# A change to a kernel

A Trainium2 kernel in raw Bass. Each change is traced through the code before it is run; then its result is given, and at the end why.

## The inputs

From the reference program:

~~~python
D_MODEL = 1024
BATCH = 1
SEQ = 256
DEPTH = 2
CHUNK = 64
N_MIXERS = 3
ROPE_THETA = 500000.0
EPS = 1e-6
NEG = -1e30
SWA_HEADS = 16
SWA_KV_HEADS = 2
SWA_HEAD_DIM = 64
SWA_WINDOW = 128
SWA_WINDOW_CHUNKS = SWA_WINDOW // CHUNK
SWA_ROT_DIM = SWA_HEAD_DIM // 4
SWA_QKV_DIM = (SWA_HEADS + 2 * SWA_KV_HEADS) * SWA_HEAD_DIM
SSM_D_INNER = 2 * D_MODEL
SSM_HEAD_DIM = 64
SSM_HEADS = SSM_D_INNER // SSM_HEAD_DIM
SSM_GROUPS = 8
SSM_STATE = 128
SSM_CONV = 4
SSM_BLOCK = CHUNK
SSM_CONV_DIM = SSM_D_INNER + 2 * SSM_GROUPS * SSM_STATE
SSM_IN_DIM = SSM_D_INNER + SSM_CONV_DIM + SSM_HEADS
MLA_HEADS = 16
MLA_Q_RANK = 768
MLA_KV_RANK = 256
MLA_NOPE_DIM = 64
MLA_ROPE_DIM = 32
MLA_V_DIM = 64
MLA_Q_BLOCK = 128
MLA_DOWN_DIM = MLA_Q_RANK + MLA_KV_RANK + MLA_ROPE_DIM
D_FF = 3584
N_EXPERTS = 8
TOP_K = 2
kernel_name = 'hybrid_swa_ssd_mla_moe_trunk'
~~~

The reference program's inputs, by name, type and shape:

~~~text
x: float32 [1, 256, 1024]
positions: int32 [1, 256]
ln_mix: float32 [2, 1024]
ln_ffn: float32 [2, 1024]
ln_final: float32 [1024]
swa_w_qkv: float32 [1, 1024, 1280]
swa_b_qkv: float32 [1, 1280]
swa_sinks: float32 [1, 16]
swa_w_o: float32 [1, 1024, 1024]
ssm_w_in: float32 [1, 1024, 6176]
ssm_conv_w: float32 [1, 4, 4096]
ssm_conv_b: float32 [1, 4096]
ssm_dt_bias: float32 [1, 32]
ssm_a_log: float32 [1, 32]
ssm_d: float32 [1, 32]
ssm_norm: float32 [1, 2048]
ssm_w_out: float32 [1, 2048, 1024]
mla_w_down: float32 [0, 1024, 1056]
mla_q_norm: float32 [0, 768]
mla_kv_norm: float32 [0, 256]
mla_w_uq: float32 [0, 768, 1536]
mla_w_ukv: float32 [0, 256, 2048]
mla_w_o: float32 [0, 1024, 1024]
ffn_w_gu: float32 [1, 1024, 7168]
ffn_w_down: float32 [1, 3584, 1024]
moe_w_router: float32 [1, 1024, 8]
moe_w_gu: float32 [1, 8, 1024, 7168]
moe_w_down: float32 [1, 8, 3584, 1024]
~~~

## The kernel

This version passes the check below. Parts that the changes do not touch are left out, as marked.

~~~python
import math
from contextlib import ExitStack
import numpy as np
import concourse.bass as bass
from concourse import mybir
ALU = mybir.AluOpType
ACT = mybir.ActivationFunctionType
F32 = mybir.dt.float32
F32R = mybir.dt.float32r
I32 = mybir.dt.int32
BF16 = mybir.dt.bfloat16
AXX = mybir.AxisListType.X
AXXY = mybir.AxisListType.XY
P = 128
T = 256
TT = T // P
# ... lines 17 to 20 left out
HEADS, KV, HD = 16, 2, 64
PAIRS = HEADS // 2
QKV = (HEADS + 2 * KV) * HD
ROT = HD // 4
NF = ROT // 2
# ... lines 26 to 36 left out
CONV = 4
CT = (DI + 2 * G * N) // P
E = 8
# ... lines 40 to 47 left out
def build(nc, x, positions, ln_mix, ln_ffn, ln_final, swa_w_qkv, swa_b_qkv, swa_sinks, swa_w_o,
# ... lines 49 to 56 left out
    with ctx:
# ... lines 58 to 81 left out
        QKV0, WO0, FGU0 = 0, 6, 10
# ... lines 83 to 94 left out
        _, decay_mov, decay_stat, after, ident_r = phase(
            w_hi_again=((SPLIT, SLOT), F32R), decay_mov=((TT, REP, P), F32R), decay_stat=((2, 3, P), F32R),
            after=((P,), F32R), ident_r=((P,), F32R))
# ... lines 98 to 101 left out
        chunk_used = sem("chunk_used")
# ... lines 103 to 116 left out
        invf = sb("invf", [P, NF])
        vT = sb("vT", [P, P])
        cwT = sb("cwT", [P, CONV, CT])
        sinks_in = sb("sinks_in", [P, HEADS])
        sinks = sb("sinks", [P, HEADS])
# ... lines 122 to 126 left out
        pos_i = sb("pos_i", [P, TT], I32)
        st = sb("st", [P, 5, 8])
        trig = sb("trig", [P, 4, TT, 2 * NF])
        column = trig[:].rearrange("p a t f -> p (a t f)")
        sm = sb("sm", [P, TT, 4, HEADS])
        dts = sb("dts", [P, 12, 2 * SH])
        rt = sb("rt", [P, 16, TT * E])
# ... lines 134 to 139 left out
        slots = sb("slots", [P, 2, TT])
        slots_i = sb("slots_i", [P, 2, TT], I32)
        last_i = sb("last_i", [P, 1], I32)
        xg_rows = nc.dram_tensor("xg_rows", (2 * E + 2, P, D), F32).ap()
        y_rows = nc.dram_tensor("y_rows", (2 * E, P, D), F32).ap()
        qkv, kd, qT, kT, vmid, prob, pT, oT_hi, bias_q1, mask_pair = phase(
            qkv=((TT, QKV), F32), kd=((TT, KV, 2, HD), F32), qT=((PAIRS, T), F32), kT=((KV, T), F32),
            vmid=((KV * HD,), F32), prob=((TT, HEADS, P), F32), pT=((HEADS, P), F32),
            oT_hi=((PAIRS, T), F32R), bias_q1=((512,), F32), mask_pair=((2 * CH,), BF16))
        oT_lo, = phase(oT_lo=((PAIRS, T), F32R))
# ... lines 150 to 160 stand in the diff
        z, _, acc, Xdt, arg, yg_T, sq_acc, XC_last, U = phase(
            z=((G, TT, 256), F32), under_yT_lo=((KI, T), F32), acc=((4, T), F32),
            Xdt=((TT, REP * 64), F32), arg=((3, REP, P), F32), yg_T=((2, T), F32),
            sq_acc=((2, T), F32), XC_last=((4, T), F32), U=((4, T + 3), F32))
        XC = [xs[:, 0].rearrange("p (a b) -> p a b", b=T), xs[:, 1].rearrange("p (a b) -> p a b", b=T), XC_last]
        yT_hi, yT_lo = phase(yT_hi=((KI, T), F32R), yT_lo=((KI, T), F32R))
        skip = rt[:, 10]
        m_sg, m_hh, m_hT_hi, m_hT_lo, xgT_hi, xgT_lo, xg, yg, gain_row, cmp8 = phase(
            m_sg=((2, 512), F32), m_hh=((2, 512), F32), m_hT_hi=((KF, P), F32R), m_hT_lo=((KF, P), F32R),
            xgT_hi=((KD, P), F32R), xgT_lo=((KD, P), F32R), xg=((D,), F32), yg=((D,), F32),
# ... lines 171 to 175 left out
        bank = [ctx.enter_context(nc.psum_tensor(f"bank{i}", [P, 512], F32)) for i in range(8)]
# ... lines 177 to 194 left out
        pos_loaded, vec_loaded, bc_loaded, bias_loaded, dtw_loaded = map(
            sem, ("pos_loaded", "vec_loaded", "bc_loaded", "bias_loaded", "dtw_loaded"))
        const_ready, vec_T, vec_sb = map(sem, ("const_ready", "vec_T", "vec_sb"))
        sq_done, var_done, sqrt_done, xs_done, xT_mm, hT_done, h_done = map(
            sem, ("sq_done", "var_done", "sqrt_done", "xs_done", "xT_mm", "hT_done", "h_done"))
        angle_done, trig_done, qkv_mm, qkv_sb, rope_done, qkT_mm, qkT_sb, s_mm, sm_sub, sm_exp = map(
            sem, ("angle_done", "trig_done", "qkv_mm", "qkv_sb", "rope_done", "qkT_mm", "qkT_sb", "s_mm",
                  "sm_sub", "sm_exp"))
        p_ready, pT_mm, pT_sb, o_mm, o_sb, wo_mm = map(
            sem, ("p_ready", "pT_mm", "pT_sb", "o_mm", "o_sb", "wo_mm"))
# ... lines 205 to 224 left out
            sem, ("rows_ready", "rows_sent", "xg_loaded", "xg_T", "xg_hi", "xg_lo"))
        m_silu, m_h, m_T, m_This, m_Tsb, m_y, m_ysb, y_stored, y_got_in = map(
            sem, ("m_silu", "m_h", "m_T", "m_This", "m_Tsb", "m_y", "m_ysb", "y_stored", "y_got_in"))
        y_free, zeros_ready, rows_cleared = map(sem, ("y_free", "zeros_ready", "rows_cleared"))
        out_ready, out_stored = map(sem, ("out_ready", "out_stored"))
        ffn_gain_loaded, gain_loaded = map(sem, ("ffn_gain_loaded", "gain_loaded"))
        hT_his, hT_los, o_los, f_This, c_yThi = map(sem, ("hT_his", "hT_los", "o_los", "f_This", "c_yThi"))
        block = ctx.enter_context(nc.Block())
        @block.sync
# ... lines 234 to 239 stand in the diff
                    width = sum(p[3] for p in pieces)
                    dst = ring[:, n % RING, 0:k * width].rearrange("p (k n) -> p k n", n=width)
                    sp.dma_start(dst[:, :, a:a + w], src).then_inc(slot_loaded[n % RING], 16)
            def experts_chunks(at, e, a, b):
                for c in range(a, b):
                    sp.wait_ge(lo_ready, at * LAYER_CHUNKS + (MOE0 + c - RING + 1))
                    if c < 4 * NJ:
                        k0, k, a, n = gu_chunk(c)
                        src = block_of(moe_w_gu[0, e], k0, k, a, n)
# ... lines 249 to 252 left out
                    sp.dma_start(dst, src).then_inc(slot_loaded[c % RING], 16)
            experts_chunks(0, 0, 0, RING)
            sp.wait_ge(r_passes, 1)
            last = sp.value_load(last_i[0:1, 0:1], min_val=E - 1, max_val=2 * E - 1)
            with sp.Fori(0, last, E) as first:
                with sp.Fori(0, E - 1) as e:
# ... lines 259 to 262 left out
            for t in range(TT):
                sp.wait_ge(out_ready, t + 1)
                sp.dma_start(out[0, t * P:(t + 1) * P], xs[:, t]).then_inc(out_stored, 16)
            sp.wait_ge(out_stored, 16 * TT)
        @block.gpsimd
        def _(pool_e):
# ... lines 269 to 279 left out
            for i in range(NF):
                pool_e.memset(invf[:, i:i + 1], float(np.float32(THETA ** (-2.0 * i / ROT))))
# ... lines 282 to 291 left out
            pool_e.memset(root_table[:], 0.0).then_inc(const_ready, 1)
# ... lines 293 to 334 left out
                for t in range(TT):
                    pool_e.indirect_dma_start(xs[:, t], None, y_rows.rearrange("i p d -> (i p) d"),
                                              bass.IndirectOffsetOnAxis(slots_i[:, i, t:t + 1], 0)
                                              ).then_inc(y_got_in, 16)
        @block.scalar
        def _(act):
            for t, loaded in enumerate((x0_loaded, x1_loaded)):
                act.dma_start(h[:, t], x[0, t * P:(t + 1) * P]).then_inc(loaded, 16)
            for a, src in ((0, ln_ffn), (16, ssm_norm), (32, ssm_conv_b)):
# ... lines 344 to 352 stand in the diff
                load_roots(q)
                for t in range(TT):
                    act.wait_ge(ready, counts[t])
                    act.activation(xs[:, t, :], h[:, t, :], ACT.Square,
                                   accum_out=st[:, q, t:t + 1]).then_inc(sq_done, 1)
                act.wait_ge(var_done, q + 1)
                act.activation(st[:, q, 4:6], st[:, q, 2:4], ACT.Sqrt).then_inc(sqrt_done, 1)
            split = [0]
            def ahead(n):
                while split[0] <= min(n, MOE0 - 1):
                    m = split[0]
                    act.wait_ge(slot_loaded[m % RING], loads_until(m))
                    if m >= SPLIT:
                        act.wait_ge(chunk_used, m - SPLIT + 1)
                    w = sum(p[3] * p[1] for p in stream[m])
                    act.activation(w_hi[:, m % SPLIT, 0:w], ring[:, m % RING, 0:w], ACT.Copy).then_inc(hi_ready, 1)
                    split[0] += 1
# ... lines 370 to 379 left out
            act.wait_ge(const_ready, 1)
# ... lines 381 to 394 left out
            act.activation(trig[:, 3], trig[:, 2], ACT.Sin).then_inc(trig_done, 1)
            act.activation(root_table[:, 7:8], ones[:, 7:8], ACT.Exp)
            ahead(6)
            def heads_T(part):
                if part == 0:
                    act.wait_ge(qkT_mm, 1)
                    act.activation(kT.rearrange("p a (t n) -> p t a n", t=TT),
                                   bank[0][:].rearrange("p (t a n) -> p t a n", t=TT, a=KV), ACT.Copy).then_inc(qkT_sb, 1)
                for t in range(TT):
                    act.wait_ge(qkT_mm, 2 + 2 * part + t)
                    act.activation(qT[:, 4 * part:4 * part + 4, t * P:(t + 1) * P],
                                   bank[6 + t][:].rearrange("p (a b) -> p a b", b=P), ACT.Copy).then_inc(qkT_sb, 1)
            def exponentials(part, t):
                act.wait_ge(sm_sub, 2 * part + t + 1)
                act.activation(of_part(t, 2, part), of_part(t, 2, part), ACT.Exp)
                for p in range(2):
                    for i in range(4):
                        s = p * PAIRS + 4 * part + i
                        ins = act.activation(prob[:, t, s], bank[S_BANKS[part, t][p]][:, i * P:(i + 1) * P], ACT.Exp,
                                             scale=HD ** -0.5, bias=sm[:, t, 1, s:s + 1],
                                             accum_out=sm[:, t, 3, s:s + 1])
                ins.then_inc(sm_exp, 1)
            def weights_T(part, t):
                if part == 1:
                    act.wait_ge(o_mm, t + 1)
                for p in range(2):
                    act.wait_ge(pT_mm, 4 * part + 2 * t + p + 1)
                    s = p * PAIRS + 4 * t
                    act.activation(pT[:, s:s + 4, :], bank[S_BANKS[part, t][p]][:].rearrange("p (a b) -> p a b", b=P),
                                   ACT.Copy).then_inc(pT_sb, 1)
            def heads_out(part, t):
                act.wait_ge(o_mm, 2 * part + t + 1)
                act.activation(oT_hi[:, 4 * part:4 * part + 4, t * P:(t + 1) * P],
                               bank[O_BANK[part, t]][:].rearrange("p (a b) -> p a b", b=P), ACT.Copy).then_inc(o_sb, 1)
# ... lines 429 to 447 stand in the diff
            act.wait_ge(h_done, 2)
            square(1, 0)
            norm_hi(1, (0, 1))
            ahead(FGU0 + 1)
            act.wait_ge(h_done, 4)
            norm_hi(1, (2, 3))
            square(1, 1)
            ahead(FGU0 + 2)
            norm_root(1)
            act.wait_ge(inv_ready, 1)
            for j in range(NJ + 1):
                for b in range(TT):
                    if j < NJ:
                        ahead(FGU0 + 4 * j + 3)
                        act.wait_ge(*((f_gate, j + 1), (chunk_used, FGU0 + 4 * j + 2))[b])
# ... lines 463 to 491 left out
            for n in range(4):
                for t in range(TT):
                    i = 2 * n + t
                    ahead(Z0 + 2 * n + 3)
                    if n == 3:
                        act.wait_ge(hn_done, t + 1)
                        act.wait_ge(chunk_used, Z0 + 7 + t)
                        act.activation(hT_hi[:, 4 * t:4 * t + 4], hT[:, 4 * t:4 * t + 4], ACT.Copy).then_inc(hn_hi, 1)
                    act.wait_ge(*((c_z, n + 1), (chunk_used, Z0 + 2 * n + 2))[t])
# ... lines 501 to 513 left out
            for s in range(G + 2):
# ... lines 515 to 517 left out
                if s < G:
                    for i in range(2):
                        act.wait_ge(*((c_proj, s + 1), (chunk_used, GR0 + 2 * s + 2))[i])
                        if s >= 1:
                            act.wait_ge(c_xc, 4 * s)
                        for a in (2 * i, 2 * i + 1):
                            act.activation(acc[:, a], bank[i][:, (a % 2) * T:(a % 2 + 1) * T], ACT.Copy,
                                           scale=cwT[:, CONV - 1, tiles[a]:tiles[a] + 1])
# ... lines 526 to 539 left out
                    for i, ct in enumerate(tiles):
                        act.activation(XC[s % 3][:, i], acc[:, i], ACT.Silu,
                                       bias=vT[:, 48 + ct:49 + ct]).then_inc(c_xc, 1)
# ... lines 543 to 548 left out
                if g >= 0:
                    act.wait_ge(c_gated, g + 1)
                    for k in range(2):
                        act.activation(yT_hi[:, 2 * g + k], yg_T[:, k], ACT.Copy,
                                       scale=vT[:, 32 + 2 * g + k:33 + 2 * g + k]).then_inc(c_yThi, 1)
# ... lines 554 to 563 left out
            def ahead_e(at, a, b, depth=HI):
                for c in range(a, b):
                    act.wait_ge(slot_loaded[c % RING], at * (LAYER_CHUNKS // RING * 16)
                                + (slot_base[c % RING] + 16 * (c // RING + 1)))
                    act.wait_ge(chunk_used, at * LAYER_CHUNKS + (MOE0 + c - depth + 1))
# ... lines 569 to 583 left out
            act.activation(rt[:, 2], rt[:, 1], ACT.Exp).then_inc(r_exp, 1)
            for k in range(KD):
                act.wait_ge(first_mm, (1, 1, 2, 2, 3, 3, 4, 5)[k])
                act.activation(xgT_hi[:, k], first_rows[k], ACT.Copy,
                               scale=vT[:, 24 + k:25 + k]).then_inc(first_hi, 1)
# ... lines 589 to 599 left out
            def expert(it, is_last):
# ... lines 601 to 604 left out
                for j, wide in enumerate(WIDE):
                    up = FIRST[j] + 2 * wide
                    ahead_e(it, FIRST[j] + LEAD, up + LEAD)
                    for i in range(wide):
                        act.wait_ge(chunk_used, it * LAYER_CHUNKS + (MOE0 + up))
# ... lines 610 to 637 left out
                for i in range(2):
                    act.wait_ge(*((m_y, it + 1), (chunk_used, it * LAYER_CHUNKS + (MOE0 + LAYER_CHUNKS)))[i])
# ... lines 640 to 649 left out
            for n in range(2):
                for t in range(TT):
                    act.wait_ge(h_final, 2 * n + t + 1)
                    act.activation(xs[:, t, 512 * n:512 * (n + 1)], h[:, t, 512 * n:512 * (n + 1)], ACT.Square,
                                   accum_out=rt[:, 12, 2 * n + t:2 * n + t + 1]).then_inc(sq_final, 1)
# ... lines 655 to 660 left out
        def _(pe):
# ... lines 662 to 667 left out
            def have(n):
                pe.wait_ge(lo_ready, n + 1)
            hTs = (hT_hi, hT_lo)
# ... lines 671 to 691 left out
            def half_product(n, half, t, w, stat, o, start, stop):
                wv = part(chunk(n, w), slice(0, 4))
                for k in range(4):
                    ins = product(o, part(stat, 4 * half + k, slice(t * P, (t + 1) * P)), part(wv, k),
                                  start and k == 0, stop and k == 3)
                return ins
# ... lines 698 to 703 left out
            for t in range(TT):
                for half in range(2):
                    pe.wait_ge(hT_los, 2 * t + half + 1)
                    have(QKV0 + half)
                    ins = half_product(QKV0 + half, half, t, 256, hTs, bank[t][:, 0:256], half == 0, half == 1)
                    if t == 1:
                        ins.then_inc(chunk_used, 1)
                if t == 0:
                    ins.then_inc(qkv_mm, 1)
            pe.wait_ge(vec_loaded, 4 * 16)
            pe.wait_ge(const_ready, 1)
            pe.transpose(bank[7][:, 0:64], vecs[0:64, :], ident[0:64, 0:64])
            pe.transpose(bank[7][:, P:2 * P], cwr[:], ident[:]).then_inc(vec_T, 1)
            for half in range(2):
                have(QKV0 + 2 + half)
                for t in range(TT):
# ... lines 720 to 728 stand in the diff
                    for t in range(TT):
                        for a in range(KV):
                            ins = pe.transpose(bank[0][:, (t * KV + a) * P:(t * KV + a + 1) * P],
                                               kd[:, t, a].rearrange("p a b -> p (a b)"), ident[:])
                    ins.then_inc(qkT_mm, 1)
                else:
                    pe.wait_ge(qkT_sb, 3)
                for t in range(TT):
                    if part == 0 and t == 1:
                        pe.wait_ge(vec_sb, 1)
                    for a in range(4):
                        ins = pe.transpose(bank[6 + t][:, a * P:(a + 1) * P],
                                           qkv[:, t, (4 * part + a) * P:(4 * part + a + 1) * P], ident[:])
                    ins.then_inc(qkT_mm, 1)
            def scores(part, t):
                pe.wait_ge(qkT_sb, 3 * part + 2 + t if part == 0 else 5)
                banks = [bank[S_BANKS[part, t][p]] for p in range(2)]
                if t == 0:
                    for o in banks:
                        pe.matmul(o[0:CH, :].rearrange("p (i b k) -> p i b k", i=4, b=2)[:, :, 1, :], one_row,
                                  hidden_key.unsqueeze(2).to_broadcast([1, 4, CH]), start=True, stop=True)
                for i in range(4):
                    pair = 4 * part + i
                    for c in (2 * t, 2 * t + 1):
                        half = c % 2
                        keys = {0: ((0, 1),), 1: ((0, 2),), 2: ((2, 1), (1, 1)), 3: ((2, 2),)}[c]
                        for b, (kc, n) in enumerate(keys):
                            for p, o in enumerate(banks):
                                r = slice(p * HD, (p + 1) * HD)
                                ins = pe.matmul(o[half * CH:(half + 1) * CH, i * P + b * CH:i * P + (b + n) * CH],
                                                qT[r, pair, c * CH:(c + 1) * CH], kT[r, part, kc * CH:(kc + n) * CH],
                                                start=True, stop=True)
                                if (i, c, b) == (3, 2 * t + 1, len(keys) - 1):
                                    ins.then_inc(s_mm, 1)
            def weights_T(part, t):
                for p in range(2):
                    pe.wait_ge(p_ready, 4 * part + 2 * t + p + 1)
                    for i in range(4):
                        ins = pe.transpose(bank[S_BANKS[part, t][p]][:, i * P:(i + 1) * P],
                                           prob[:, t, p * PAIRS + 4 * part + i], ident[:])
                    ins.then_inc(pT_mm, 1)
            def values(part, t):
                pe.wait_ge(pT_sb, 4 * part + 2 * t + 2)
                o = bank[O_BANK[part, t]][:].rearrange("p (i b n) -> p i b n", i=4, b=2)
                for c in (2 * t, 2 * t + 1):
                    v = (vmid[:, part * HD:(part + 1) * HD] if c == 2 else
                         qkv[:, t, (HEADS + KV + part) * HD:(HEADS + KV + part + 1) * HD])
                    for p in range(2):
                        ins = pe.matmul(o[p * HD:(p + 1) * HD, :, c % 2], v,
                                        pT[:, p * PAIRS + 4 * t:p * PAIRS + 4 * t + 4, (c % 2) * CH:(c % 2 + 1) * CH],
                                        start=True, stop=True)
                ins.then_inc(o_mm, 1)
            oTs = (oT_hi, oT_lo)
            def wo(half, n, t):
# ... lines 783 to 810 stand in the diff
            raw_transposes(0)
            wo(1, 1, 1).then_inc(chunk_used, 1)
            def times_1024(n, stat, outs, done):
                for half in range(2):
                    have(n + half)
                    for t in range(TT):
                        ins = half_product(n + half, half, t, 512, stat, outs[t], half == 0, half == 1)
                        if t == 1 or half == 1:
                            ins.then_inc((done, chunk_used)[t], 1)
            def first_1024(n, stat, outs, done, at, between):
                for t in range(TT):
                    for half in range(2):
                        have(n + half)
                        pe.wait_ge(hT_los, at + 2 * t + half + 1)
                        ins = half_product(n + half, half, t, 512, stat, outs[t], half == 0, half == 1)
                        if t == 1:
                            ins.then_inc(chunk_used, 1)
# ... lines 828 to 834 left out
            first_1024(FGU0, hTs, [bank[0][:], bank[1][:]], f_gate, 4, second_tile)
# ... lines 836 to 844 left out
            for j in range(NJ):
                for gu, done in ((0, f_gate), (1, f_up)):
                    if j >= 1:
                        pe.wait_ge((f_silu, f_h)[gu], 2 * j)
                    if (j, gu) != (0, 0):
                        times_1024(FGU0 + 4 * j + 2 * gu, hTs, [bank[2 * gu + b][:] for b in range(TT)], done)
# ... lines 851 to 853 left out
            def times_rows(n, stat, c, k_tiles, tiles=range(TT)):
                have(n + c)
# ... lines 856 to 862 left out
                if tiles[-1] == TT - 1:
                    ins.then_inc(chunk_used, 1)
# ... lines 865 to 880 left out
            first_1024(Z0, hTs, [bank[0][:], bank[1][:]], c_z, 8, second_tile)
# ... lines 882 to 888 left out
            for n in range(1, 4):
# ... lines 890 to 903 left out
                times_1024(Z0 + 2 * n, hTs, [bank[(2 * n + t) % 4][:] for t in range(TT)], c_z)
# ... lines 905 to 922 left out
            for s in range(G + 2):
                if s < G:
                    for half in range(2):
                        if half == 1 and s >= 2:
                            cross_decay(s - 2)
                        have(GR0 + 2 * s + half)
# ... lines 929 to 931 left out
                        for i in range(4):
                            if s >= 1 and half == 0 and i % 2 == 0:
                                pe.wait_ge(c_u, 2 * s - 1 + i // 2)
                            for k in range(4):
                                ins = product(bank[i // 2][:, (i % 2) * T:(i % 2 + 1) * T],
                                              part(wv, k, slice(i * P, (i + 1) * P)), part(hTs, 4 * half + k),
                                              half == 0 and k == 0 and i % 2 == 0,
                                              half == 1 and k == 3 and i % 2 == 1)
                            if i == 3 or (i == 1 and half == 1):
                                ins.then_inc((c_proj, chunk_used)[i // 2], 1)
# ... lines 942 to 964 left out
                if 0 <= g < G:
# ... lines 966 to 970 left out
                    for t in range(TT):
                        pe.matmul(bank[4 - t][:], after, ident_r.unsqueeze(1).to_broadcast([P, REP, P]),
# ... lines 973 to 1027 left out
            chosen = rt[:, 5].rearrange("p (t e) -> p t e", t=TT)
# ... lines 1029 to 1049 left out
            def expert(it, is_last):
# ... lines 1051 to 1061 left out
                for j, wide in enumerate(WIDE):
                    chunks, k_tiles = 2 * wide, 4 // wide
                    for gu in range(2):
                        if j >= 1:
                            pe.wait_ge((m_silu, m_h)[gu], it * NJ + 2 * j)
                        for q in range(chunks):
# ... lines 1068 to 1075 left out
                            ins.then_inc(chunk_used, 1)
# ... lines 1077 to 1088 left out
                for c in range(2 * NJ):
# ... lines 1090 to 1101 left out
                    ins.then_inc(chunk_used, 1)
# ... lines 1103 to 1112 left out
        def _(dve):
# ... lines 1114 to 1134 left out
            def norm(q, gain_at):
# ... lines 1136 to 1139 left out
                for t in range(TT):
                    for k in (0, 4):
                        dve.wait_ge(xT_mm, 4 * q + 2 * t + k // 4 + 1)
                        dve.tensor_tensor(hT[:, k:k + 4, t * P:(t + 1) * P],
                                          bank[4 + 2 * t + k // 4][:].rearrange("p (a b) -> p a b", b=P),
                                          vT[:, gain_at + k:gain_at + k + 4].unsqueeze(2).to_broadcast([P, 4, P]),
# ... lines 1146 to 1155 left out
            def ahead(n):
                while split[0] <= min(n, MOE0 - 1):
                    m = split[0]
                    dve.wait_ge(hi_ready, m + 1)
                    w = sum(p[3] * p[1] for p in stream[m])
                    dve.tensor_tensor(w_lo[:, m % SPLIT, 0:w], ring[:, m % RING, 0:w],
                                      w_hi[:, m % SPLIT, 0:w].bitcast(F32), ALU.subtract).then_inc(lo_ready, 1)
                    split[0] += 1
            def piece(i):
                return (slice(None), slice((i % 2) * 4, (i % 2) * 4 + 4), slice((i // 2) * P, (i // 2 + 1) * P))
            def raw_gain(q, i, gain_at):
                dve.wait_ge(xT_mm, 4 * q + i + 1)
                k = gain_at + 4 * (i % 2)
                dve.tensor_tensor(hT[piece(i)], bank[4 + i][:].rearrange("p (a b) -> p a b", b=P),
                                  vT[:, k:k + 4].unsqueeze(2).to_broadcast([P, 4, P]), ALU.mult).then_inc(hT_done, 1)
            dve.wait_ge(gains0_T, 1)
            dve.tensor_copy(vT[:, 0:16], bank[0][:, 0:16]).then_inc(gains0_sb, 1)
            dve.drain()
            raw_gain(0, 0, 0)
            raw_gain(0, 1, 0)
            norm_lo(0, 0)
            ahead(0)
            norm_lo(0, 1)
            ahead(1)
            raw_gain(0, 2, 0)
            raw_gain(0, 3, 0)
            norm_lo(0, 2)
# ... lines 1183 to 1188 stand in the diff
            def biased(t, a, w, o, bias):
                dve.scalar_tensor_tensor(qkv[:, t, a:a + w], o, inv[:, t:t + 1], bias, ALU.mult, ALU.add)
            dve.wait_ge(bias_loaded, 3 * 16)
# ... lines 1192 to 1207 stand in the diff
            dve.drain()
            dve.tensor_scalar(trig[:, 1], trig[:, 1], 12582912.0, None, ALU.add)
            dve.drain()
            dve.tensor_scalar(trig[:, 1], trig[:, 1], 12582912.0, None, ALU.subtract)
            dve.drain()
            left, src = 2 * math.pi, trig[:, 0]
            for bits in (5, 13, 21, 60):
                part = float(np.float32(left)) if bits == 60 else math.floor(left * 2.0 ** bits) / 2.0 ** bits
                left -= part
                dve.scalar_tensor_tensor(trig[:, 2], trig[:, 1], -part, src, ALU.mult, ALU.add)
                dve.drain()
                src = trig[:, 2]
# ... lines 1220 to 1225 stand in the diff
                sn = trig[:, 3, :, 0:NF].unsqueeze(2).to_broadcast([P, TT, n, NF])
                cs = trig[:, 3, :, NF:].unsqueeze(2).to_broadcast([P, TT, n, NF])
                tmp = rtmp[:, 0:4 * TT * n * NF].rearrange("p (a t h f) -> p a t h f", a=4, t=TT, f=NF)
                for i, (a, b) in enumerate(((t1, cs), (t2, sn), (t2, cs), (t1, sn))):
                    dve.tensor_tensor(tmp[:, i], a, b, ALU.mult)
                dve.drain()
                dve.tensor_tensor(t1, tmp[:, 0], tmp[:, 1], ALU.subtract)
                ins = dve.tensor_tensor(t2, tmp[:, 2], tmp[:, 3], ALU.add)
                dve.drain()
                return ins
            dve.wait_ge(trig_done, 1)
            rope(HEADS, KV)
            for t in range(TT):
                dve.tensor_copy(kd[:, t], qkv[:, t, HEADS * HD:(HEADS + KV) * HD].rearrange("p (a d) -> p a d", a=KV)
                                .unsqueeze(2).to_broadcast([P, KV, 2, HD]))
                src = qkv[(1 - t) * CH:(2 - t) * CH, t, (HEADS + KV) * HD:QKV]
                dve.tensor_copy(vmid[(1 - t) * CH:(2 - t) * CH, :], src)
            for t in range(TT):
                dve.wait_ge(*((qkv_mm, 2), (chunk_used, 4))[t])
# ... lines 1245 to 1253 stand in the diff
                              sinks_in[:].rearrange("p (a b) -> p b a", b=2), -1.0, None, ALU.mult)
# ... lines 1255 to 1261 stand in the diff
                    dve.wait_ge(s_mm, 4 * part + 2 * t + p + 1)
                    s = p * PAIRS + 4 * part
                    dve.tensor_reduce(sm[:, t, 0, s:s + 4],
                                      bank[S_BANKS[part, t][p]][:].rearrange("p (a b) -> p a b", b=P), AXX, ALU.max)
                less = sinks[:].rearrange("p (a x i) -> p x a i", a=2, x=2)[:, part]
                dve.drain()
                dve.scalar_tensor_tensor(of_part(t, 1, part), of_part(t, 0, part), -scale, less, ALU.mult, ALU.min)
                dve.drain()
                dve.tensor_tensor(of_part(t, 2, part), of_part(t, 1, part), less, ALU.subtract).then_inc(sm_sub, 1)
            def normed(part, t):
                dve.wait_ge(sm_exp, 2 * part + t + 1)
                dve.tensor_tensor(of_part(t, 3, part), of_part(t, 3, part), of_part(t, 2, part), ALU.add)
                dve.drain()
                dve.reciprocal(of_part(t, 3, part), of_part(t, 3, part))
                dve.drain()
                for p in range(2):
                    s = p * PAIRS + 4 * part
                    dve.tensor_tensor(prob[:, t, s:s + 4], prob[:, t, s:s + 4],
                                      sm[:, t, 3, s:s + 4].unsqueeze(2).to_broadcast([P, 4, P]),
                                      ALU.mult).then_inc(p_ready, 1)
            def out_lo(part, t):
                dve.wait_ge(o_sb, 2 * part + t + 1)
# ... lines 1284 to 1309 stand in the diff
                dve.wait_ge(*ready)
                hh = h[:, t, 512 * n:512 * (n + 1)]
                dve.tensor_tensor(hh, hh, bank[2 * t + n][:], ALU.add).then_inc(h_done, 1)
            residual(0, 0, (wo_mm, 1))
            residual(0, 1, (wo_mm, 2))
            raw_gain(1, 0, 16)
            raw_gain(1, 1, 16)
            norm_lo(1, 0)
            norm_lo(1, 1)
            residual(1, 0, (chunk_used, WO0 + 3))
            residual(1, 1, (chunk_used, WO0 + 4))
# ... lines 1321 to 1348 left out
            for j in range(NJ):
# ... lines 1350 to 1353 left out
                for b in range(TT):
                    dve.wait_ge(*((f_up, j + 1), (chunk_used, FGU0 + 4 * j + 4))[b])
# ... lines 1356 to 1368 left out
            residual(1, 0, (chunk_used, FDN0 + KF // 2))
            residual(1, 1, (chunk_used, FDN0 + KF // 2))
# ... lines 1371 to 1411 left out
            dve.scalar_tensor_tensor(by_t[8], by_t[9], -1.0,
                                     dts[:, 5, 0:SH].unsqueeze(1).to_broadcast([P, TT, SH]), ALU.mult,
# ... lines 1414 to 1416 left out
            for half in range(2):
                dve.tensor_tensor(hT[:, 4 * half:4 * half + 4], hT[:, 4 * half:4 * half + 4],
                                  bank[5][:, 0:T].unsqueeze(1).to_broadcast([P, 4, T]), ALU.mult).then_inc(hn_done, 1)
# ... lines 1420 to 1425 left out
            sums = acol[:, 0:3 * SH].rearrange("p (b h) -> p b h", b=3).unsqueeze(2).to_broadcast([P, 3, 4, SH])
# ... lines 1427 to 1432 left out
            def decay_parts():
# ... lines 1434 to 1452 left out
                dve.tensor_tensor(decay_mov, arg[:, 2, 0:TT].unsqueeze(2).to_broadcast([P, TT, REP, P]),
                                  of_head.unsqueeze(1).unsqueeze(3).to_broadcast([P, TT, REP, P]),
# ... lines 1455 to 1458 left out
            for s in range(G + 2):
                if s == G - 1:
                    ahead(SO0 + 1)
                if s < G:
                    dve.wait_ge(c_u, 2 * s + 2)
                    for tap in range(CONV - 1):
                        for i, ct in enumerate((2 * s, 2 * s + 1, KI + s, KI + G + s)):
                            ins = dve.scalar_tensor_tensor(acc[:, i], U[:, i, tap:tap + T], cwT[:, tap, ct:ct + 1],
# ... lines 1467 to 1486 left out
                if 0 <= g < G:
# ... lines 1488 to 1491 left out
                    for t in range(TT):
                        xt = bank[2][:, t * T:(t + 1) * T].rearrange("p (r c) -> p r c", r=REP)
                        ins = dve.tensor_tensor(Xdt[:, t].rearrange("p (r c) -> p r c", r=REP), xt,
                                                by_t[9][:, t, hs].unsqueeze(2).to_broadcast([P, REP, 64]), ALU.mult)
# ... lines 1496 to 1498 left out
                    for b, of in ((0, 0), (1, 2)):
                        dve.wait_ge(c_exp0, 2 * g + b + 1)
                        dve.tensor_tensor(arg[:, b], arg[:, b], cb[:, of].unsqueeze(1).to_broadcast([P, REP, P]),
                                          ALU.mult)
                g = s - 2
                if g >= 0:
                    dve.wait_ge(c_yThi, 2 * g + 2)
                    for k in range(2):
                        dve.scalar_tensor_tensor(yT_lo[:, 2 * g + k], yg_T[:, k],
                                                 vT[:, 32 + 2 * g + k:33 + 2 * g + k],
# ... lines 1509 to 1511 left out
                if 0 <= g < G:
                    dve.wait_ge(c_exp, g + 1)
                    cb = bank[5][:, P:2 * P].unsqueeze(1).to_broadcast([P, REP, P])
# ... lines 1515 to 1522 left out
            def ahead_e(at, a, b):
                for c in range(a, b):
                    dve.wait_ge(hi_ready, at * LAYER_CHUNKS + (MOE0 + c + 1))
                    dve.wait_ge(chunk_used, at * LAYER_CHUNKS + (MOE0 + c - SPLIT + 1))
# ... lines 1527 to 1529 left out
            for t in range(TT):
                dve.wait_ge(*((so_first, 1), (chunk_used, SO0 + KI // 2))[t])
# ... lines 1532 to 1541 left out
            r2 = [rt[:, i] for i in range(16)]
            r3 = [rt[:, i].rearrange("p (t e) -> p t e", t=TT) for i in range(16)]
# ... lines 1544 to 1547 left out
            lj = r3[0].unsqueeze(2).to_broadcast([P, TT, E, E])
            le = r3[0].unsqueeze(3).to_broadcast([P, TT, E, E])
# ... lines 1550 to 1552 left out
            dve.tensor_tensor(c[1], c[1], jlt[:].unsqueeze(1).to_broadcast([P, TT, E, E]), ALU.mult)
# ... lines 1554 to 1560 left out
            dve.tensor_reduce(rt[:, 7, 0:TT], r3[0], AXX, ALU.max)
# ... lines 1562 to 1564 left out
            dve.tensor_tensor(r3[1], r3[0], rt[:, 7, 0:TT].unsqueeze(2).to_broadcast([P, TT, E]), ALU.subtract)
            dve.drain()
            dve.tensor_tensor(r3[1], r3[1], inv.unsqueeze(2).to_broadcast([P, TT, E]), ALU.mult).then_inc(r_max, 1)
# ... lines 1568 to 1570 left out
            dve.scalar_tensor_tensor(rt[:, 11, 0:TT], r3[5][:, :, 0], -FAR, place[:, :, 0], ALU.mult, ALU.add)
            dve.drain()
            for t in range(TT):
                ins = dve.tensor_scalar(sel_first[:, t], column, rt[:, 11, t:t + 1], inv[:, t:t + 1], ALU.is_equal,
# ... lines 1575 to 1577 left out
            dve.tensor_reduce(rt[:, 9, 0:1], bank[0][:, 0:E], AXX, ALU.max)
            dve.tensor_scalar(r3[6], place, P - 0.5, float((E - 1) * P), ALU.is_gt, ALU.mult)
            dve.drain()
            dve.tensor_scalar(rt[:, 9, 1:2], rt[:, 9, 0:1], P + 0.5, float(E), ALU.is_gt, ALU.mult)
            dve.tensor_tensor(r3[6], r3[6], first_slot[:], ALU.add)
            dve.drain()
            dve.tensor_scalar(last_i[:], rt[:, 9, 1:2], float(E - 1), None, ALU.add).then_inc(r_passes, 1)
            dve.tensor_tensor(r3[6], r3[6], place, ALU.add)
            dve.drain()
            dve.tensor_tensor(by_choice[:], choice[:], r3[6].unsqueeze(1).to_broadcast([P, 2, TT, E]), ALU.mult)
# ... lines 1588 to 1591 left out
            for k in range(KD):
                dve.wait_ge(first_hi, (2, 2, 4, 4, 6, 6, 7, 8)[k])
                ins = dve.scalar_tensor_tensor(xgT_lo[:, k], first_rows[k], vT[:, 24 + k:25 + k],
# ... lines 1595 to 1604 left out
            def shares():
# ... lines 1606 to 1608 left out
                dve.tensor_reduce(rt[:, 8, 0:TT], r3[4], AXX, ALU.add)
                dve.drain()
                dve.reciprocal(rt[:, 8, 0:TT], rt[:, 8, 0:TT])
                dve.tensor_tensor(by_choice[:], choice[:], r3[4].unsqueeze(1).to_broadcast([P, 2, TT, E]), ALU.mult)
                dve.drain()
                dve.tensor_reduce(gates[:], by_choice[:], AXX, ALU.add)
                dve.tensor_tensor(rt[:, 13, 0:TT], r3[4][:, :, E - 1], rt[:, 8, 0:TT], ALU.mult)
                dve.tensor_scalar(rt[:, 9, 2:3], rt[:, 9, 1:2], float(P), (E - 1) * P + FAR, ALU.mult, ALU.add)
                dve.drain()
                dve.tensor_tensor(gates[:], gates[:], rt[:, 8, 0:TT].unsqueeze(1).to_broadcast([P, 2, TT]), ALU.mult)
                dve.tensor_scalar(rt[:, 14, 0:TT], r3[6][:, :, E - 1], rt[:, 9, 2:3], None, ALU.subtract)
                dve.drain()
                for t in range(TT):
                    ins = dve.tensor_scalar(sel_last[:, t], column, rt[:, 14, t:t + 1], rt[:, 13, t:t + 1],
# ... lines 1623 to 1633 left out
            def expert(it, is_last):
# ... lines 1635 to 1639 left out
                def hidden(j):
                    for i in range(WIDE[j]):
                        f = 2 * j + i
                        dve.wait_ge(chunk_used, it * LAYER_CHUNKS + (MOE0 + FIRST[j] + 4 * WIDE[j]))
# ... lines 1644 to 1681 left out
            dve.wait_ge(chunk_used, last * LAYER_CHUNKS + (MOE0 + LAYER_CHUNKS))
# ... lines 1683 to 1689 left out
            dve.tensor_tensor(st[:, 4, 0:2], rt[:, 12, 0:2], rt[:, 12, 2:4], ALU.add)
# ... lines 1691 to 1696 left out
_INS = ["x", "positions", "ln_mix", "ln_ffn", "ln_final", "swa_w_qkv", "swa_b_qkv", "swa_sinks", "swa_w_o",
# ... lines 1698 to 1712 left out
~~~

## The check

Each version is built for the chip and then run in the instruction-level simulator with its race detector on. The run must end, and the outputs must be finite and agree with the reference within bounds. A version can fail by a data race, a semaphore race, a deadlock, NaN or inf, wrong values, a read of memory that it has not written, or a refusal by the build. The simulator fills memory that was never written with NaN and refuses most reads of bytes that still belong to an earlier tile.

## Change 1, to the kernel above

~~~diff
--- before.py
+++ after.py
@@ -150,11 +150,11 @@
         one_row, hidden_key = mask_pair[0:1, 0:CH], mask_pair[0:1, CH:CH + 1]
         bias_q0 = prob[:].rearrange("p a b c -> p (a b c)")[:, 0:512]
         bias_kv = prob[:].rearrange("p a b c -> p (a b c)")[:, 512:768]
-        rtmp = pT[:].rearrange("p a b -> p (a b)")[:, 0:4 * TT * HEADS // 2 * NF]
+        rtmp = pT[:, 4:8].rearrange("p a b -> p (a b)")[:, 0:4 * TT * HEADS // 2 * NF]
         vecs = pT[:, 8]
         cwr = pT[:, 9]
         gains0 = pT[:, 10]
-        S_BANKS = {(0, 0): (1, 2), (0, 1): (3, 0), (1, 0): (4, 5), (1, 1): (6, 7)}
+        S_BANKS = {(0, 0): (0, 1), (0, 1): (2, 3), (1, 0): (4, 5), (1, 1): (6, 7)}
         O_BANK = {(0, 0): 1, (0, 1): 3, (1, 0): 4, (1, 1): 6}
         f_hT_hi, f_hT_lo = phase(f_hT_hi=((KF, T), F32R), f_hT_lo=((KF, T), F32R))
         f_sg, f_hh = xs[:, 0].rearrange("p (t n) -> p t n", t=TT), xs[:, 1].rearrange("p (t n) -> p t n", t=TT)
@@ -234,6 +234,10 @@
         def _(sp):
             sp.dma_start(gains0[0:16, :], ln_mix.rearrange("l (k p) -> (l k) p", p=P)).then_inc(gains0_loaded, 16)
             for n, pieces in enumerate(stream):
+                if n == 2:
+                    for t in range(TT):
+                        sp.dma_start(pos_i[:, t:t + 1], positions[0, t * P:(t + 1) * P].unsqueeze(1)
+                                     ).then_inc(pos_loaded, 16)
                 if n >= RING:
                     sp.wait_ge(lo_ready, n - RING + 1)
                 for src, k, a, w in pieces:
@@ -344,9 +348,6 @@
                 rows = src.rearrange("l (k p) -> (l k) p", p=P)
                 act.dma_start(vecs[a:a + rows.shape[0], :], rows).then_inc(vec_loaded, 16)
             act.dma_start(cwr, ssm_conv_w[0].rearrange("j (k p) -> (j k) p", p=P)).then_inc(vec_loaded, 16)
-            for t in range(TT):
-                act.dma_start(pos_i[:, t:t + 1], positions[0, t * P:(t + 1) * P].unsqueeze(1)
-                              ).then_inc(pos_loaded, 16)
             def load_roots(q):
                 act.activation(root_table[:, q:q + 1], ones[:, q:q + 1], ACT.Sqrt)
             def norm(q, ready, counts):
@@ -429,19 +430,19 @@
             heads_T(0)
             ahead(7)
             exponentials(0, 0)
-            heads_T(1)
             exponentials(0, 1)
             weights_T(0, 0)
+            heads_out(0, 0)
+            heads_T(1)
             weights_T(0, 1)
-            heads_out(0, 0)
+            ahead(8)
             heads_out(0, 1)
             exponentials(1, 0)
-            ahead(8)
             exponentials(1, 1)
             weights_T(1, 0)
             ahead(9)
+            heads_out(1, 0)
             weights_T(1, 1)
-            heads_out(1, 0)
             heads_out(1, 1)
             ahead(10)
             load_roots(1)
@@ -720,9 +721,6 @@
                     ins = half_product(QKV0 + 2 + half, half, t, 512, hTs, bank[2 + t][:], half == 0, half == 1)
                     if t == 1 or half == 1:
                         ins.then_inc((qkv_mm, chunk_used)[t], 1)
-            have(QKV0 + 4)
-            half_product(QKV0 + 4, 0, 0, 512, hTs, bank[4][:], True, False)
-            half_product(QKV0 + 4, 0, 1, 512, hTs, bank[5][:], True, False).then_inc(chunk_used, 1)
             def heads_T(part):
                 pe.wait_ge(rope_done, part + 1)
                 if part == 0:
@@ -783,28 +781,31 @@
                 have(WO0 + 2 * half + n)
                 pe.wait_ge(o_los, 2 * half + t + 1)
                 return half_product(WO0 + 2 * half + n, half, t, 512, oTs, bank[2 * t + n][:], half == 0, half == 1)
+            have(QKV0 + 4)
+            half_product(QKV0 + 4, 0, 0, 512, hTs, bank[4][:], True, False)
             heads_T(0)
+            half_product(QKV0 + 4, 0, 1, 512, hTs, bank[5][:], True, False).then_inc(chunk_used, 1)
+            scores(0, 0)
+            scores(0, 1)
             have(QKV0 + 5)
             half_product(QKV0 + 5, 1, 0, 512, hTs, bank[4][:], False, True).then_inc(qkv_mm, 1)
             half_product(QKV0 + 5, 1, 1, 512, hTs, bank[5][:], False, True).then_inc(chunk_used, 1)
-            scores(0, 0)
-            scores(0, 1)
+            weights_T(0, 0)
+            values(0, 0)
             heads_T(1)
+            wo(0, 0, 0)
+            weights_T(0, 1)
             scores(1, 0)
             scores(1, 1)
-            weights_T(0, 0)
-            weights_T(0, 1)
-            values(0, 0)
             values(0, 1)
-            wo(0, 0, 0)
+            wo(0, 1, 0)
             wo(0, 0, 1).then_inc(chunk_used, 1)
             weights_T(1, 0)
-            wo(0, 1, 0)
+            wo(0, 1, 1).then_inc(chunk_used, 1)
+            values(1, 0)
             weights_T(1, 1)
-            values(1, 0)
-            wo(0, 1, 1).then_inc(chunk_used, 1)
+            wo(1, 0, 0).then_inc(wo_mm, 1)
             values(1, 1)
-            wo(1, 0, 0).then_inc(wo_mm, 1)
             wo(1, 1, 0).then_inc(wo_mm, 1)
             wo(1, 0, 1).then_inc(chunk_used, 1)
             pe.wait_ge(h_done, 2)
@@ -1183,6 +1184,14 @@
             norm_lo(0, 3)
             dve.wait_ge(sq_done, 2)
             variance(D, st[:, 0], var_done)
+            dve.wait_ge(pos_loaded, 32)
+            dve.wait_ge(const_ready, 1)
+            posf = rt[:, 0, 0:TT]
+            dve.tensor_copy(posf, pos_i[:])
+            dve.drain()
+            for t in range(TT):
+                for i in range(2):
+                    dve.tensor_scalar(trig[:, 0, t, i * NF:(i + 1) * NF], invf[:], posf[:, t:t + 1], None, ALU.mult)
             ahead(2)
             inv = inverse(st[:, 0], sqrt_done, 1)
             ahead(3)
@@ -1192,16 +1201,6 @@
             for t in range(TT):
                 dve.wait_ge(*((qkv_mm, 1), (chunk_used, 2))[t])
                 biased(t, 1024, 256, bank[t][:, 0:256], bias_kv)
-            ahead(4)
-            dve.wait_ge(pos_loaded, 32)
-            dve.wait_ge(const_ready, 1)
-            posf = rt[:, 0, 0:TT]
-            dve.tensor_copy(posf, pos_i[:])
-            dve.drain()
-            for t in range(TT):
-                for i in range(2):
-                    dve.tensor_scalar(trig[:, 0, t, i * NF:(i + 1) * NF], invf[:], posf[:, t:t + 1], None, ALU.mult)
-            dve.drain()
             for i, quarter in ((0, 0.0), (1, 0.25)):
                 f = slice(i * NF, (i + 1) * NF)
                 dve.tensor_scalar(trig[:, 1, :, f], trig[:, 0, :, f], 1.0 / (2 * math.pi), quarter, ALU.mult, ALU.add)
@@ -1220,6 +1219,10 @@
             dve.tensor_scalar(trig[:, 2, :, NF:], trig[:, 2, :, NF:], math.pi / 2, None, ALU.add)
             dve.drain()
             dve.tensor_scalar(trig[:, 2], trig[:, 2], -3.1415925, 3.1415925, ALU.max, ALU.min).then_inc(angle_done, 1)
+            dve.wait_ge(vec_T, 1)
+            dve.tensor_copy(vT[:, 16:80], bank[7][:, 0:64])
+            dve.tensor_copy(cwT[:].rearrange("p a b -> p (a b)"), bank[7][:, P:2 * P]).then_inc(vec_sb, 1)
+            ahead(4)
             def rope(head, n):
                 v = qkv[:, :, head * HD:(head + n) * HD].rearrange("p t (h d) -> p t h d", d=HD)
                 t1, t2 = v[:, :, :, 0:NF], v[:, :, :, NF:2 * NF]
@@ -1245,9 +1248,6 @@
                 biased(t, 0, 512, bank[2 + t][:], bias_q0)
             dve.drain()
             rope(0, HEADS // 2).then_inc(rope_done, 1)
-            dve.wait_ge(vec_T, 1)
-            dve.tensor_copy(vT[:, 16:80], bank[7][:, 0:64])
-            dve.tensor_copy(cwT[:].rearrange("p a b -> p (a b)"), bank[7][:, P:2 * P]).then_inc(vec_sb, 1)
             ahead(5)
             dve.wait_ge(bc_loaded, 5 * 16)
             dve.tensor_scalar(sinks[:].rearrange("p (b a) -> p b a", b=2),
@@ -1255,7 +1255,6 @@
             dve.drain()
             dve.tensor_tensor(rw[:], rw[:], vT[:, 24:32].unsqueeze(2).to_broadcast([P, KD, E]),
                               ALU.mult).then_inc(rwg_ready, 1)
-            ahead(6)
             scale = HD ** -0.5
             def largest(part, t):
                 for p in range(2):
@@ -1284,26 +1283,27 @@
                 at = (slice(None), slice(4 * part, 4 * part + 4), slice(t * P, (t + 1) * P))
                 dve.tensor_tensor(oT_lo[at], bank[O_BANK[part, t]][:].rearrange("p (a b) -> p a b", b=P),
                                   oT_hi[at].bitcast(F32), ALU.subtract).then_inc(o_los, 1)
+            largest(0, 0)
+            largest(0, 1)
+            ahead(6)
+            normed(0, 0)
             dve.wait_ge(qkv_mm, 3)
             biased(0, 512, 512, bank[4][:], bias_q1)
             dve.wait_ge(chunk_used, 6)
             biased(1, 512, 512, bank[5][:], bias_q1)
             dve.drain()
             rope(HEADS // 2, HEADS // 2).then_inc(rope_done, 1)
-            largest(0, 0)
-            largest(0, 1)
-            normed(0, 0)
+            out_lo(0, 0)
+            normed(0, 1)
+            ahead(7)
             largest(1, 0)
-            normed(0, 1)
+            out_lo(0, 1)
             largest(1, 1)
-            ahead(7)
-            out_lo(0, 0)
-            out_lo(0, 1)
             normed(1, 0)
             ahead(8)
             normed(1, 1)
+            out_lo(1, 0)
             ahead(9)
-            out_lo(1, 0)
             out_lo(1, 1)
             ahead(10)
             def residual(t, n, ready):
~~~

### Trace

1. Hunks in order.
 - `rtmp` moves from the first 512 elements of `pT` to `pT[:, 4:8]`. `S_BANKS` (0,0),(0,1) become (0,1),(2,3).
 - The position DMAs move from the ACT queue to SP, at `n == 2`.
 - ACT: `heads_out(0, 0)` and `heads_T(1)` swap around, `ahead(8)` precedes `heads_out(0, 1)`, and `heads_out(1, 0)` precedes `weights_T(1, 1)`.
 - PE: chunks 4 and 5, scores, `heads_T(1)`, values and `wo` are reordered.
 - DVE: the angle start moves earlier and loses a drain, and the `vec_T` copies move up. Second-half bias and rope follow `normed(0, 0)`, and `out_lo(0, 0)` follows at once.

2. `rtmp`: 4*2*8*8 = 512 elements, exactly four `pT` rows. Does it meet `weights_T`? t=0 writes rows 0-3 and 8-11; t=1 writes 4-7 and 12-15. The latter needs `p_ready` 3, raised by `normed(0, 1)` after the second rope. Disjoint or ordered.

3. Positions: two DMAs raise `pos_loaded` by 32 and DVE waits for 32; `const_ready` covers `invf`. The dropped drain sits between `trig[:, 0]` and its reader. `inverse` now runs in between; its body is left out. `biased` reads `inv` with no printed drain after that call, which points to a drain inside it.

4. Banks, part 0. `scores(0, 0)` writes 0 and 1 after `qkT_sb` 2, so ACT has read kT from bank 0. `scores(0, 1)` writes 2 and 3, read by DVE before `rope_done` 1. `values(0, 0)` writes bank 1 after `pT_sb` 2. `wo(0, 1, 0)` reuses bank 1 after `o_los` 1. `wo(0, 1, 1)` takes bank 3 after `o_los` 2. The chunk 4/5 sums stay in banks 4 and 5, with no start=True write there in between. `vec_sb` guards bank 7.

5. Counts. `qkT_mm` runs 1-3, then 4-5; `qkv_mm` reaches 3 and `chunk_used` 6 before the second bias reads. `o_mm` is 1, 2, 3, 4 in values order, and `heads_out(1, 0)` waits 3, raised before PE `weights_T(1, 1)`. These close.

6. Does `ahead(8)` block? It waits `chunk_used` 9-SPLIT. With SPLIT 3 that is 6, already given. With SPLIT 2 it is 7, from `wo(0, 0, 1)`, which needs `o_los` 2 and hence `heads_out(0, 1)`, now later on ACT: a cycle. SPLIT's value is left out. It remains open.

7. `out_lo(0, 0)` now runs before PE is known to have finished `heads_T(1)`. Does `oT_lo` share bytes with a live buffer? It has its own call, `oT_lo, = phase(oT_lo=...)`. How `phase` places things is not printed, but its uses tell. The SSM call holds z (8*2*256 = 4096 elements) and then a placeholder `under_yT_lo`; a separate call gives `yT_hi` and `yT_lo`. The placeholder makes sense only if each call starts again at the same base. Likewise `w_hi_again` leads another call. So `oT_lo` (8*256 = 2048 elements) lies on the first 2048 of `qkv` (2*1280 = 2560).

8. Check that overlay against the kernel before the change. Part 0 of `oT_lo` is elements 0-1023, exactly tile 0's q. V of tile 0 is 1152-1279, written only by `out_lo(1, 1)`, after `o_mm` 4 and all values. V of tile 1 starts at 2432, past 2048. PE ran `heads_T(1)` before `values(0, 0)`, so `o_mm` 1 proved q dead. The overlay fits.

9. Now run the new order. PE: `weights_T(0, 0)`, `values(0, 0)` raising `o_mm` 1, then `heads_T(1)`, which waits `rope_done` 2 and transposes `qkv[:, t, (4 * part + a) * P:...]`: for t=0, elements 512-1023. DVE: second rope raises `rope_done` 2, then `out_lo(0, 0)` waits only for `o_sb` 1. ACT raises it in `heads_out(0, 0)` after `o_mm` 1, before its own `heads_T(1)`. The DVE write covers 0-127, 256-383, 512-639 and 768-895.

10. Does a wait order the write after PE's reads of 512-639 and 768-895? `qkT_mm` 4 is waited on only by ACT, after `heads_out(0, 0)`. DVE waits on nothing PE raises after `values(0, 0)`. Both sides are released by the same rope, so the accesses overlap freely. The Trainium skill's overview says engines run in parallel unless a semaphore stands between them. Lost reads would also corrupt q for part 1.

11. Ranking: the unordered write of `oT_lo` over q still being transposed holds on every schedule, given the overlay. The step 6 cycle depends on an unseen constant, and the use of `ahead(FGU0 + 4 * j + 3)` before the `f_gate` wait suits SPLIT 3 better. The forecast is a data race on SBUF between DVE `out_lo(0, 0)` and PE `heads_T(1)`.

Verdict before the run: it fails with a data race (chance of passing: 8 in 100).

### Result

The version failed with a data race.

~~~text
RaceCondition: Single-core race (core 0)
WRITE(oT_lo) without proper synchronization with prior op READ(qkv) which is PE instruction #242, but this WRITE is only synchronized with PE instructions through #241.
Prior Instruction I-2648 :  PE Matmult wait:S[qkT_sb]>=3 out=[dt.float32@bank6_set:[[512, 128], [1, 128]]] in=[dt.float32@ident_set:[[128, 128], [1, 128]], dt.float32@qkv_set+512:[[2560, 128], [1, 128]]] start_tensor_calc=True stop_tensor_calc=True is_transpose=True tile_size=(128, 128) tile_position=(0, 0) 
Current Instruction I-7265 : DVE TensorTensor wait:S[o_sb]>=1 out=[dt.float32r@oT_lo_set:[[2048, 128], [256, 4], [1, 128]]] in=[dt.float32@bank1_set:[[512, 128], [1, 512]], dt.float32@oT_hi_set:[[2048, 128], [256, 4], [1, 128]]] op=AluOpType.subtract  update:S[o_los]++1
~~~

## Trying a fix

Steps 9 and 10 found it: DVE I-7265 waits only for `o_sb` 1, knowing PE through #241, while PE #242 (I-2648), `heads_T(1)`'s first transpose, reads `qkv_set+512`. Before `out_lo(0, 0)`, DVE needs `qkT_mm` 4, covering all four tile-0 transposes; `out_lo(0, 1)` inherits it.

~~~diff
--- before.py
+++ after.py
@@ -1294,4 +1294,5 @@
             dve.drain()
             rope(HEADS // 2, HEADS // 2).then_inc(rope_done, 1)
+            dve.wait_ge(qkT_mm, 4)
             out_lo(0, 0)
             normed(0, 1)
~~~

`qkT_mm` 4 follows the tile-0 transposes, which need only `rope_done` 2 and `qkT_sb` 3, both given earlier, so the wait closes no cycle. Part 0 of `oT_lo` ends at element 1023, clear of tile 1's q at 1792-2303; part 1 is written after `o_mm` 3, hence after `heads_T(1)`. The main risk is step 6: with SPLIT 2, `ahead(8)` would deadlock. SPLIT 3 seems likelier, so a pass is expected. Chance of passing: 82 in 100.

The patched version passed the check.

The pass confirms that `qkT_mm` 4 is enough in the simulator, and it shows that the cycle of step 6 does not close with the value that `SPLIT` has in this kernel. It does not test a chip, on which the patched version was not run. The patch cures the fault. It gives up the overlap of `out_lo(0, 0)` with the tile-0 transposes; the tile-1 transposes may still overlap it. That those read other bytes rests on the placement inferred in step 7, since `phase` is left out.

## Why change 1 failed

The message's rule decides the case: a write needs synchronization with the prior read of its bytes. Before the change, PE ran `heads_T(1)` ahead of `values(0, 0)`, so `o_mm` 1, and through it `o_sb` 1, also proved those reads finished. After the change `values(0, 0)` comes first, so `o_sb` 1 no longer covers them. A chip could be harmed too: engines run in parallel without a semaphore, so q could be overwritten before it is transposed. Not run on one.

The trace in hindsight. Steps 7 to 10 decided it and hold. Step 7 inferred the overlay from other `phase` calls because the function is left out; the message bears out the shared bytes.

Step 6 left open a cycle through `ahead(8)` that depends on the unseen `SPLIT`. The patched version still has `ahead(8)` before `heads_out(0, 1)` and ran to its end, so that doubt is settled for the simulator. Step 3 guessed a drain inside the unprinted `inverse`; the patched version keeps those lines too, and no race was reported there.

To carry over. When a reorder moves a producer of a semaphore ahead of other reads or writes on its engine, check every wait that also proved those accesses done, whether it is on that semaphore or on one that another engine raises after waiting for it, as `o_sb` is here. Look above all at accesses to another buffer that shares their bytes.
